# A change to a kernel

A Trainium2 kernel in raw Bass. Each change is traced through the code before it is run; then its result is given, and at the end why.

## The inputs

From the reference program:

~~~python
D_MODEL = 1024
BATCH = 1
SEQ = 256
DEPTH = 2
N_META = 16
BLOCK = 128
PAD = BLOCK - N_META
ROPE_THETA = 10000.0
NORM_EPS = 1e-6
MASK_VALUE = -1e30
MLA_HEADS = 8
MLA_Q_LORA = 256
MLA_KV_LORA = 128
MLA_NOPE = 64
MLA_ROPE = 32
MLA_V = 64
MLA_QK = MLA_NOPE + MLA_ROPE
SB_HEADS = 8
SB_HEAD_DIM = 64
DIFF_HEADS = 4
DIFF_HEAD_DIM = 64
DIFF_V_DIM = 2 * DIFF_HEAD_DIM
N_BRANCHES = 3
MLA_OUT = MLA_HEADS * MLA_V
SB_OUT = SB_HEADS * SB_HEAD_DIM
DIFF_QK = DIFF_HEADS * 2 * DIFF_HEAD_DIM
DIFF_OUT = DIFF_HEADS * DIFF_V_DIM
BRANCH_WIDTH = MLA_OUT + SB_OUT + DIFF_OUT
D_FF = 4 * D_MODEL
IN_SIZES = (MLA_Q_LORA, MLA_KV_LORA, MLA_ROPE,
            SB_OUT, SB_OUT, SB_OUT,
            DIFF_QK, DIFF_QK, DIFF_OUT,
            N_BRANCHES * D_MODEL)
IN_COLS = sum(IN_SIZES)
MOBA_HEAD_DIM = 128
MOBA_HEADS = D_MODEL // (2 * MOBA_HEAD_DIM)
MOBA_BLOCK = 256
MOBA_TOPK = 3
MOBA_QBLOCK = 32
GLA_DV = 128
GLA_HEADS = D_MODEL // (2 * GLA_DV)
GLA_DK = GLA_DV // 2
def setup_inputs(seed=0):
    out = dict(first_inputs(seed))
    for name, value in second_inputs(seed + 1).items():
        if name != "x":
            out[name + "_2"] = value
    return out
def setup_inputs(seed=0):
    import zlib
    import numpy as np
    out = dict(_drawn_inputs(seed))
    spreads = {}
    factors = {'mla_cq_norm_g': 8.0,
     'mla_ckv_norm_g': 6.136,
     'mla_q_norm_g': 8.0,
     'mla_k_norm_g': 7.693,
     'diff_q_norm_g': 3.447,
     'diff_k_norm_g': 3.57,
     'diff_out_norm_g': 3.11,
     'gate_b': 6.011,
     'rpe_bias_2': 10.772,
     'ev_gk_b_2': 8.0,
     'ev_norm_2': 27.923,
     'od_a_log_2': 3.989,
     'od_norm_2': 34.313}
    for name, (base, spread) in spreads.items():
        noise = np.random.default_rng([zlib.crc32(name.encode()), seed]).standard_normal(out[name].shape)
        drawn = base * np.exp(spread * noise) if base else spread * noise
        out[name] = __import__('jax').numpy.asarray(drawn.astype(out[name].dtype))
    for name, factor in factors.items():
        out[name] = (out[name] * factor).astype(out[name].dtype)
    return out
~~~

## The kernel

This version passes the check below. Parts that the changes do not touch are left out, as marked.

~~~python
import math
from contextlib import contextmanager
import numpy as np
import concourse.bass as bass
from concourse import mybir
F32 = mybir.dt.float32
ALU = mybir.AluOpType
ACT = mybir.ActivationFunctionType
AX = mybir.AxisListType.X
P = 128
D = 1024
DC = D // P
SEQ = 256
META = 16
T = META + SEQ
DEPTH = 2
EPS = 1e-6
LN_EPS = 1e-5
NEG = -1e30
TILES = [(0, META), (META, P), (META + P, P)]
Q2, Q1, Q0 = (0, T), (T, META + P), (T + META + P, META)
SW = T + META + P + META
SEGS = [(2, Q2), (1, Q1), (0, Q0)]
MLA_H, NOPE, ROPE, MV, MQK = 8, 64, 32, 64, 96
SB_H, SB_D = 8, 64
DF_H, DF_D = 4, 64
NE, TOPK, NG = 64, 6, 8
ROUTED_SCALE = 2.5
ALPHA = float((2 * DEPTH) ** 0.25)
CH = 64
WSLOT = 2048
BIG = 1e30
GROUP = 32
FOUR, HALVES, MOST = (0, 1, 2, 3), (0, 0, 1, 1), (0, 0, 0, 1)
BODY = (HALVES, FOUR, MOST, MOST, HALVES)
BODIES = 5
UNITS = 1 + len(BODY) * BODIES + 1
MORE_TABLES, SHARED_UP, SHARED_DOWN = 2, 3, 4
NOV = SEQ * TOPK // (GROUP + 1)
NU = UNITS + NOV // 2 + 2
RING = 12
OUTSIDE = 512
def rpe_bucket(dist):
    exact = 16
    d = np.maximum(dist, 1).astype(np.float32)
    large = exact + (np.log(d / exact) / math.log(2048 / exact) * 16).astype(np.int32)
    return np.where(dist < exact, dist, np.minimum(large, 31))
def rope_table(d):
    inv = np.exp(-math.log(10000.0) * (2.0 * np.arange(d // 2, dtype=np.float32) / d)).astype(np.float32)
    out = np.zeros((2, P, 3, d // 2), np.float32)
    for t, (t0, n) in enumerate(TILES):
        ang = (np.arange(t0, t0 + n, dtype=np.float32)[:, None] * inv[None]).astype(np.float32)
        out[0, :n, t], out[1, :n, t] = np.cos(ang), np.sin(ang)
    return out
def unit_kind(u):
    return HALVES if u in (0, UNITS - 1) else BODY[(u - 1) % len(BODY)]
def groups():
    n_first, n_most, n_half = 4, 2 * BODIES, 4 * BODIES
    ranks = {"first": iter(range(n_first)), 3: iter(range(n_first, n_first + n_most)),
             2: iter(range(n_first + n_most, n_first + n_most + n_half)), 1: iter(range(n_first + n_most + n_half, NE))}
    out = []
    for u in range(UNITS):
        kind = unit_kind(u)
        rank = {}
        for g, x in enumerate(kind):
            if x not in rank:
                rank[x] = next(ranks["first" if u < 2 else kind.count(x)])
            out.append((u, x, rank[x], g - kind.index(x)))
    return out
def shape_constants():
    c = {}
    i = np.arange(P)
    c["ident"] = np.eye(P)
    c["ones"] = np.ones((P, P))
    am, sm = np.zeros((P, SW)), np.zeros((P, SW))
    rs = np.ones((P, SW))
    for t, (o, w) in SEGS:
        q = TILES[t][0] + i[:, None]
        k = np.arange(w)[None]
        am[:, o:o + w] = k <= q
        sm[:, o:o + w] = k < q
        rs[:, o + w - 1] = 0
    c["causal_add"] = np.where(am > 0, 0.0, NEG)
    c["strict_neg"] = -sm
    c["strict_add"] = np.where(sm > 0, 0.0, NEG)
    c["scan_keep"] = rs
    for n, d in (("mla", ROPE), ("df", DF_D)):
        tab = rope_table(d)
        c[n + "_cos"], c[n + "_sin"] = tab[0].reshape(P, -1), tab[1].reshape(P, -1)
    k = np.arange(2 * P)[None]
    c["mb_add"] = np.concatenate([np.where(k[:, :P] <= i[:, None], 0.0, NEG), np.where(k <= i[:, None] + P, 0.0, NEG)], 1)
    same = (i[:, None] // CH) == (i[None] // CH)
    c["cum"] = same & (i[:, None] <= i[None])
    c["chunk_ones"] = same
    lev = []
    for s in range(6):
        b = 1 << s
        lev.append((i[:, None] // (2 * b) == i[None] // (2 * b)) & (i[:, None] % (2 * b) < b) & (i[None] % (2 * b) >= b))
    by_chunk = lambda m: np.concatenate([m[:CH, :CH], m[CH:, CH:]])
    c["levelT"] = np.concatenate([by_chunk(m) for m in lev], 1)
    c["chunk_cum"], c["chunk_ident"] = by_chunk(c["cum"]), by_chunk(c["ident"])
    c["gla_causalT"] = (i[:, None] % CH) <= np.arange(CH)[None]
    gk = np.ones((P, SEQ))
# ... lines 104 to 125 left out
    at, out = 0, {}
# ... lines 127 to 130 left out
CONST_W = [("ident", P), ("ones", P), ("causal_add", SW), ("strict_neg", SW), ("strict_add", SW), ("scan_keep", SW),
# ... lines 132 to 147 left out
def dense_parts():
    def wide(name, index, c0, n, rows=D, step=256, r0=0):
# ... lines 150 to 164 left out
    shared = [wide(f"sh_w_{n}_2", L, 0, 1) if n != "down" else wide("sh_w_down_2", L, 0, 1, 256, D)
# ... lines 166 to 175 left out
def slot_of(w):
    k, n = w.shape[0] // P, w.shape[1]
    out = np.zeros((P, WSLOT), w.dtype)
    out[:, 0:k * n] = w.reshape(k, P, n).transpose(1, 0, 2).reshape(P, k * n)
    return out
class Done:
    def __init__(self, nc, name, known):
        self.sem, self.n, self.known = nc.alloc_semaphore(name), 0, known.get(name, {})
        self.at, self.turns, self.loop = {}, {}, None
    def up(self, instruction, *what):
        instruction.then_inc(self.sem, 1)
        self.n += 1
        if what:
            self.at[what] = self.n
        return self.n
    def mark(self, *what):
        self.at[what] = self.n
    def of(self, *what):
        return self.known.get(what, 1)
# ... lines 195 to 197 left out
        what, i = self.loop
        return self.n + self.turns_of(*what) * i
    def turns_of(self, *what):
        return self.known.get(("turns",) + what, 1)
class Ring:
    def __init__(self, mem, depth, ready):
        self.mem, self.depth, self.ready = mem, depth, ready
    def slot(self, n, k, w):
        return self.mem[:, n % self.depth, 0:k * w].rearrange("p (k w) -> p k w", k=k)
    def landed(self, n):
        return self.ready[n % self.depth], 16 * (n // self.depth + 1)
# ... lines 209 to 217 left out
def build(nc, io, out_ap, known):
# ... lines 219 to 222 left out
    RTR, GKW, RPE = sb("RTR", [P, DEPTH, DC, NE], F32), sb("GKW", [16, 256], F32), sb("RPE", [32, 4], F32)
# ... lines 224 to 233 left out
    ARENA_N = 19608
    AR = sb("AR", [P, ARENA_N], F32)
    WD, WM = sb("wdense", [P, 4, WSLOT], F32), sb("wmoe", [P, 6, WSLOT], F32)
# ... lines 237 to 239 left out
    dense = Ring(WD, 4, [nc.alloc_semaphore(f"dense_landed{s}") for s in range(4)])
    experts_landed = [[nc.alloc_semaphore(f"experts_landed{r}_{L}") for r in range(RING)] for L in range(DEPTH)]
# ... lines 242 to 250 left out
    dense_at = known.get("dense_at", {})
# ... lines 252 to 259 left out
    def area(at, *dims):
        n = int(np.prod(dims))
        assert at + n <= ARENA_N, (at, n)
# ... lines 263 to 275 left out
    def ps(*what):
        return PS[:, bank_of.get(what, 0), :]
    ident, ones = cst("ident"), cst("ones")
    ONE = EPSC[:, 2:3]
    S = SEQ
# ... lines 281 to 283 left out
    CROW = WM[:, ADA + 2, 0:D]
# ... lines 285 to 298 left out
    GATES = [flat(wm_flat[:, 2 * WSLOT:2 * WSLOT + 12 * T], 12 * T, 12), area(A3, 12, T)]
# ... lines 300 to 318 left out
                       (gla, 1), (moba, 1), (gg, 1), (heads, 1), (gg, 1), (moba, 1), (gg, 1), (heads, 1), (moba, 1), (mv, 1),
                       (moba, 1), (mv, 1), (heads, 1), (mv, 1), (moba, 1), (heads, 1), (mv, 1), (moba, 2))
    def odd_order(ba, qkv, silu, qk, p0, p1, v0, v1, gate, gated, chunks, out):
        return in_turn((ba, 1), (qkv, 2), (ba, 1), (qkv, 1), (p0, 1), (p1, 1), (qkv, 1), (silu, 1), (p0, 1), (qkv, 1), (p0, 1),
                       (p1, 1), (silu, 1), (qkv, 1), (p1, 1), (qkv, 2), (silu, 1), (qkv, 1), (silu, 1), (qkv, 3),
                       (silu, 1), (qkv, 1), (silu, 1), (qkv, 3), (silu, 1), (qkv, 1), (silu, 1), (qk, 1), (qkv, 1), (qk, 1),
                       (qk, 1), (qk, 1), (qkv, 1), (qk, 1), (qk, 1), (qk, 1), (qkv, 1), (qk, 1), (qk, 1), (qk, 1),
                       (qkv, 1), (qk, 1), (qk, 1), (qkv, 1), (p0, 1), (p1, 1), (qkv, 1), (p0, 1), (p1, 1), (qkv, 1),
                       (p0, 1), (p1, 1), (silu, 1), (gate, 1), (silu, 1), (silu, 1),
                       (p0, 1), (p1, 1), (silu, 1), (gate, 1), (p0, 1), (p1, 1), (v0, 1),
                       (p0, 1), (p1, 1), (gate, 1), (p0, 1), (p1, 1), (v1, 1), (gate, 1),
                       (p0, 1), (p1, 1), (gate, 1), (p0, 1), (p1, 1), (gate, 1),
                       (p0, 1), (p1, 1), (gate, 1), (p0, 1), (p1, 1), (gate, 1),
                       (p0, 1), (p1, 1), (gated, 1), (p0, 1), (p1, 1), (gated, 1), (p0, 1), (chunks, 1), (p1, 1),
                       (chunks, 2), (out, 1), (chunks, 2), (out, 1), (chunks, 1), (out, 2), (chunks, 2), (out, 1), (chunks, 1), (out, 2),
                       (chunks, 2), (out, 1), (chunks, 1), (out, 5))
    F, RL = area(0, 32, T), area(32 * T, 8, T)
    SQF = area(0, DC, T)
    WA = [WORK[:, SW * j:SW * (j + 1)] for j in range(8)]
    PT0 = [WORK[:, 8 * SW + j * 656:8 * SW + j * 656 + T] for j in range(2)]
    PT1 = [WORK[:, 8 * SW + j * 656 + T:8 * SW + (j + 1) * 656] for j in range(2)]
    E_MIX, E_MQ, E_MK, E_MV = area(0, DC, S), area(2048, 4, S), area(3072, 4, S), area(4096, 2, 512)
    E_GQ, E_GK, E_GV, E_GG = area(5120, 2, S), area(5632, 2, S), area(6144, 2, 512), area(7168, 4, S)
    E_GL, E_RB, E_RPB, E_BIAS = area(8192, S), area(8448, 4, 512), area(10496, 4, P), area(11008, 4, 384)
    E_PB = [area(12544 + 384 * j, 384) for j in range(2)]
    E_PT = [area(8448 + 384 * j, 384) for j in range(4)]
    E_LG, E_BC, E_KE, E_QE, E_KN = [area(14080 + 512 * j, 2, S) for j in range(5)]
    E_DL, E_KNT, E_OG = area(16640, 2, 4), area(16648, 2, S), area(17160, 4, S)
    E_ATM, E_STA = area(18184, 4, 2, CH), area(18696, 2, P)
    skew = nc.dram_tensor("skew", (P, 4, 512), F32, kind="Internal").ap()
    O_MIX, O_GATE, O_KV, O_QC = area(0, DC, S), area(2048, 8, S), area(4096, 16, S), area(8192, 8, S)
    O_BA, O_BETA, O_GD, O_SP, O_EA = (area(10240, 2, 16), area(10272, 2, 8), area(10288, 2, 8), area(10304, 2, 8),
                                     area(10320, 8))
    O_STATE, O_SMALL = area(10328, 8, P), area(11352, 2, 32)
    O_KEEP = 11416
    O_RAW = [wm_flat[:, 10 * DC * P + j * (S + 3):10 * DC * P + (j + 1) * (S + 3)] for j in range(4)]
    O_TILES = [AR[:, O_KEEP + j * DC * P:O_KEEP + (j + 1) * DC * P] for j in range(8)]
    O_TILES += [wm_flat[:, j * DC * P:(j + 1) * DC * P] for j in range(10)]
    O_SQ = [area(4096 + 512 * j, 8, CH) for j in range(2)]
    CHUNKS = [(0, 0), (0, 1), (1, 0), (1, 1)]
    HALF = [slice(0, CH), slice(CH, P)]
    O_Q, O_K, O_V = area(8192, 4, 8, CH), area(4096, 4, 8, CH), area(6144, 4, 8, CH)
    O_FOURS = [x[:, :, 4 * q:4 * q + 4, :] for x in (O_Q, O_K, O_V) for q in range(2)]
    O_HALVES = [area(4 * S * j, 4, 4, CH) for j in range(2)]
    LN_SQ = area(0, DC, S)
    def odd_tiles(t):
        a = O_TILES[9 * t:9 * t + 9]
        long = [x.rearrange("p (h c) -> p h c", h=8) for x in a[0:6]]
        short = [x[:, 512 * j:512 * j + 512].rearrange("p (h c) -> p h c", h=8) for x in a[6:9] for j in range(2)]
        return long + short
    class At:
        def __init__(self):
            self.at = 0
        def get(self, *dims):
            self.at += int(np.prod(dims))
            return area(self.at - int(np.prod(dims)), *dims)
    ar = At()
    M_SC, M_SE, M_WT = ar.get(2, NE), ar.get(2, 72), ar.get(2, NE)
    M_G8, M_GS, M_GM = ar.get(2, 8, 8), ar.get(2, 12), ar.get(2, 8)
    M_M8, M_RP, M_Y = ar.get(2, 8), ar.get(2, 72), ar.get(2, D)
    M_SEL, M_WC = ar.get(2, NE), ar.get(2, 4, 2)
    M_HT, M_EX, M_XG, M_XT = ar.get(2, D), ar.get(2, 2, S), ar.get(DC, P), ar.get(D)
    M_PM, M_PWT, M_IW = ar.get(2, 4, GROUP), ar.get(2, P), ar.get(NU, 2)
    M_RKG, M_WTG = ar.get(2, 4 * NU), ar.get(2, 4 * NU)
    M_TURN, M_RKT, M_ONE = ar.get(2 * S), ar.get(S), ar.get(4 * UNITS)
    M_KEY, M_CMP, M_COL = ar.get(NE), ar.get(NE), ar.get(16)
    M_MORE, M_BELOW, M_RKO = ar.get(4 * (NU - UNITS)), ar.get(4 * (NU - UNITS)), ar.get(S)
    M_NT, M_EVEN, M_ABOVE = ar.get(2), ar.get(NU - UNITS), ar.get(4)
    M_IX = sb("IX", [P, 2], mybir.dt.uint32)
    M_NUM = ar.get(SEQ)
    M_PM1, M_WC1 = ar.get(2, 4, GROUP), ar.get(2, 4, 2)
    tokens = [nc.dram_tensor(f"tokens{L}", (SEQ, D), F32, kind="Internal").ap() for L in range(DEPTH)]
    tokens_stored = [nc.alloc_semaphore(f"tokens_stored{L}") for L in range(DEPTH)]
    numbered = [nc.alloc_semaphore(f"numbered{L}") for L in range(DEPTH)]
    first_numbered = [nc.alloc_semaphore(f"first_numbered{L}") for L in range(DEPTH)]
    tokens_landed = [nc.alloc_semaphore(f"tokens_landed{L}") for L in range(DEPTH)]
    M_HB, M_YE, M_HM = ar.get(2, P), ar.get(2, 512), ar.get(256)
    AHEAD = ARENA_N - 2 * WSLOT
    SHD = area(AHEAD - WSLOT, 2, D)
    SHU = M_Y.rearrange("p t d -> p (t d)")
    shared_up_landed, shared_down_landed = nc.alloc_semaphore("shared_up_landed"), nc.alloc_semaphore("shared_down_landed")
    assert ar.at <= AHEAD - WSLOT, ar.at
    B_GU, B_X, B_D = 4, 5, (6, 7)
    def weights(L, e):
        return [io["experts"][L, e, which] for which in range(3)]
    def ring_slot(r, at):
        if r < 6:
            return WM[:, r]
        if r < 8:
            return AR[:, AHEAD + (r - 6) * WSLOT:AHEAD + (r - 5) * WSLOT]
        return WD[:, (at + r - 8) % dense.depth]
    def gate_up_loads(u, kind):
        return [(which, u, x) for which in range(2) for x in sorted(set(kind))]
    def down_loads(u, kind):
        return [(2, u, x) for x in sorted(set(kind))]
    LOADS = gate_up_loads(0, unit_kind(0)) + [x for u in range(1, UNITS) for x in
                                              gate_up_loads(u, unit_kind(u)) + down_loads(u - 1, unit_kind(u - 1))]
    LOADS += down_loads(UNITS - 1, unit_kind(UNITS - 1))
    MORE_AT = len(LOADS) - 8
    def weights_at(L, e):
        return [io["experts"][L, bass.ds(e, 1), which].rearrange("o p w -> (o p) w") for which in range(3)]
    @contextmanager
    def repeat(engine, done, n, *what):
        before = done.n
        with engine.Fori(0, n) as i:
            done.loop = what, i
            yield i
            done.loop = None
        done.turns[what] = done.n - before
        if isinstance(n, int):
            done.n = before + n * done.turns[what]
    def tensor_program():
        PE, VE, AC = PES[0], VES[0], ACS[0]
        owed, turn, held = [[] for _ in range(8)], [0], []
        uses = [0]
        def reader(j):
            return (VE, AC)[j % 2]
        def mm(out, lhsT, rhs, start=True, stop=True):
            return te.matmul(out, lhsT, rhs, start=start, stop=stop, skip_group_check=True)
        def transposed(out, src):
            n = src.shape[0]
            return te.matmul(out, src, ident[0:n, 0:n], start=True, stop=True, is_transpose=True, skip_group_check=True)
        def bank(what, *readers):
            while turn[0] % 8 in held:
                turn[0] += 1
            b = turn[0] % 8
            turn[0] += 1
            for done, label in owed[b]:
                te.wait_ge(done.sem, done.of(*label))
            owed[b] = [(done, what) for done in readers]
            assert what not in bank_of, what
            bank_of[what] = b
            return PS[:, b, :]
        def take(k, w):
            n = uses[0]
            uses[0] += 1
            te.wait_ge(*dense.landed(n))
            return dense.slot(n, k, w)
        def used(n=None):
            dense_at[uses[0] - 1 if n is None else n] = (PES.index(PE), PE.n)
        def sum_k(out, lhs, rhs, more=True):
            for j, (a, b) in enumerate(zip(lhs, rhs)):
                m = mm(out, a, b, start=j == 0, stop=j == len(lhs) - 1)
            return m
        def column_sums(what, src, width):
            o = bank(what, AC)
            PE.up(sum_k(o[:, 0:width], [ones] * len(src), src), *what)
        def feature_steps(what, src, kc, width, n_slots, readers, fresh=None):
            for s in range(n_slots):
                n, slot = uses[0], take(kc, 256)
                for j in range(2):
                    label = what + (2 * s + j,)
# ... lines 471 to 479 left out
        def token_steps(what, src, kc, tiles, n_slots, readers, step=256, leave=()):
            for s in range(n_slots):
                use, slot = uses[0], take(kc, step)
                for t, (t0, n) in enumerate(tiles):
# ... lines 484 to 497 left out
                    if t == len(tiles) - 1:
                        used(use)
                    yield
        def to_feature(what, TMt, groups, d, readers, leave=()):
# ... lines 502 to 537 left out
        def first_layer(L):
            lo = META if L == DEPTH - 1 else 0
            o = bank(("x square sums", L), AC)
            for c in range(DC):
                if L == 0:
                    te.wait_ge(AC.sem, AC.of("x squared", c // 4))
                elif c % 2 == 0:
                    q = max(2, c // 2)
                    te.wait_ge(AC.sem, AC.of("ff2 squared", L - 1, q % 2) + AC.turns_of("ff2", L - 1) * (q // 2))
                m = mm(o[:, 0:T], ones, SQX[:, c, :], start=c == 0, stop=c == DC - 1)
# ... lines 548 to 650 left out
            def branch_steps(br):
                for s in range(2):
                    slot, use = take(4, 512), uses[0] - 1
                    for j in range(4):
# ... lines 655 to 658 left out
                        if j == 3:
                            used(use)
# ... lines 661 to 697 left out
            def add_square(c):
                te.wait_ge(AC.sem, AC.of("x2 squared", L, c))
                return mm(squares[:, 0:T - lo], ones, SQF[:, c, 0:T - lo], start=c == 0, stop=c == DC - 1)
# ... lines 701 to 709 left out
                    m = mm(o[:, k * P:(k + 1) * P], CA[:, 4 * q + k:4 * q + k + 1].broadcast_to([P, P]), ident)
                PE.up(m, "c by rows", L, q)
            for b in range(8):
                for done, label in owed[b]:
                    te.wait_ge(done.sem, done.of(*label))
                owed[b] = []
            n0 = uses[0]
            per = VE.turns_of("ff1", L)
            with repeat(te, PE, 4, "ff1", L) as i:
                for s in range(4):
                    te.wait_ge(dense.ready[(n0 + s) % 4], 16 * ((n0 + s) // 4 + 1) + 16 * i)
                    slot = dense.slot(n0 + s, DC, 256)
                    for j in range(2):
                        b = 2 * s + j
                        te.wait_ge(VE.sem, VE.of("ff1 squared", L, b) - per + per * i)
                        for k in range(DC):
                            if b == 0:
                                te.wait_ge(VE.sem, VE.of("h2", L, k))
                            m = mm(PS[:, b, lo:T], slot[:, k, j * P:(j + 1) * P], H[:, k, lo:T], start=k == 0, stop=k == DC - 1)
                        PE.up(m, "ff1", L, b)
                    PE.mark("ff1 used", L, s)
            for i in range(4):
                for s in range(4):
                    dense_at[n0 + 4 * i + s] = (0, PE.at[("ff1 used", L, s)] + i * PE.turns[("ff1", L)])
            uses[0] += 16
            n0 = uses[0]
            te.wait_ge(VE.sem, VE.of("ff1 squared", L, 7) + 3 * per)
            per = VE.turns_of("ff2", L)
            with repeat(te, PE, 2, "ff2", L) as i:
                for u in range(2):
                    te.wait_ge(VE.sem, VE.of("ff2 added", L, u) - per + per * i)
                    for s in range(4):
                        te.wait_ge(dense.ready[(n0 + s) % 4], 16 * ((n0 + s) // 4 + 1 + u) + 32 * i)
                        slot = dense.slot(n0 + s, DC, 256)
                        for j in range(2):
                            for k in range(DC):
                                m = mm(PS[:, 2 * u + j, lo:T], slot[:, k, j * P:(j + 1) * P], F[:, 8 * s + k, lo:T],
                                       start=s == 0 and k == 0, stop=s == 3 and k == 7)
                        PE.up(m, "ff2 used", L, u, s)
            for i in range(2):
                for u in range(2):
                    for s in range(4):
                        dense_at[n0 + 8 * i + 4 * u + s] = (0, PE.at[("ff2 used", L, u, s)] + i * PE.turns[("ff2", L)])
            uses[0] += 16
            te.wait_ge(VE.sem, VE.of("ff2 ends", L))
        def layer_norm(what, x, steps):
            o = bank((what, "sums"), VE)
            held.append(bank_of[(what, "sums")])
            def add_sum(c):
                te.wait_ge(VE.sem, VE.of(*x, c))
                return mm(o[:, 0:S], ones, X2[:, c, :], start=c == 0, stop=c == DC - 1)
            for c, _ in enumerate(steps):
                if c > 0:
                    add_sum(c - 1)
            PE.up(add_sum(DC - 1), what, "sums")
            held.clear()
            o = bank((what, "square sums"), AC)
            for c in range(DC):
                te.wait_ge(AC.sem, AC.of(what, "squared", c))
                m = mm(o[:, 0:S], ones, LN_SQ[:, c, :], start=c == 0, stop=c == DC - 1)
            PE.up(m, what, "square sums")
        def norm_heads(what, n, scratch):
            for j in range(n):
                te.wait_ge(AC.sem, AC.of(*what, "squared", j))
                for q in range(2):
                    o = bank(what + ("sums", j, q), AC)
                    PE.up(mm(o, ones, scratch[j % 2][:, 2 * q:2 * q + 2, :]), *what, "sums", j, q)
                yield
        def even_mixer():
            te.wait_ge(VE.sem, VE.of("even h"))
            both = lambda j: reader(j)
            slot = take(DC, 16)
            o = bank(("gl",), VE)
            PE.up(sum_k(o[0:16, 0:S], [slot[:, k, :] for k in range(DC)], [H[:, k, 0:S] for k in range(DC)]), "gl")
            used()
            run(feature_steps(("gq",), H, DC, S, 1, both))
            run(feature_steps(("gk",), H, DC, S, 1, both))
            te.wait_ge(VE.sem, VE.of("even rpe"))
            for h in range(4):
                o = bank(("even rb", h), reader(h))
                PE.up(mm(o, E_RPB[0:32, h, :], cst("bucket_rev", 32)), "even rb", h)
            te.wait_ge(VE.sem, VE.of("gl"))
            def gla():
                for c in range(2):
                    o = bank(("gate rank", c), VE)
                    PE.up(mm(o[:, 0:S], GKW[:, c * P:(c + 1) * P], E_GL[0:16, :]), "gate rank", c)
                yield
                yield
                yield
                te.wait_ge(VE.sem, VE.of("kn"))
                for t in range(2):
                    o = bank(("knt", t), VE)
                    for a in range(2):
                        m = transposed(o[:, a * P:(a + 1) * P], E_KN[:, a, t * P:(t + 1) * P])
                    PE.up(m, "knt", t)
                yield
                for h in range(4):
                    d0 = 64 * (h % 2)
                    o = bank(("gla a", h), VE)
                    for n in range(4):
                        r0, t = 64 * (n % 2), n // 2
                        tok = slice(n * CH, (n + 1) * CH)
                        m = mm(o[r0:r0 + 64, t * CH:(t + 1) * CH], E_KE[d0:d0 + 64, h // 2, tok], E_QE[d0:d0 + 64, h // 2, tok])
                    PE.up(m, "gla a", h)
                    if h % 2:
                        yield
                te.wait_ge(VE.sem, VE.of("gv", 1, 0))
                te.wait_ge(AC.sem, AC.of("gv", 1, 1))
                for h in range(4):
                    te.wait_ge(VE.sem, VE.of("gla a", h))
                    bb = [bank(("gla o", h, r), reader(r)) for r in range(2)]
                    for n in range(4):
                        r0, t = 64 * (n % 2), n // 2
                        m = mm(bb[n % 2][:, t * CH:(t + 1) * CH], E_GV[r0:r0 + 64, t, h * P:(h + 1) * P], E_ATM[r0:r0 + 64, h, t, :])
                        if n >= 2:
                            PE.up(m, "gla o", h, n % 2)
                    if h % 2:
                        yield
                te.wait_ge(VE.sem, VE.of("knt", 1))
                for n in range(4):
                    r0, t = 64 * (n % 2), n // 2
                    tok = slice(n * CH, (n + 1) * CH)
# ... lines 832 to 904 left out
        def odd_mixer():
# ... lines 906 to 922 left out
            def qk_norms():
                for j in range(4):
                    yield
                    te.wait_ge(AC.sem, AC.of("odd qk", "squared", j))
                    for q in range(2):
                        label = ("odd qk", "sums", j, q)
                        o = bank(label, AC)
                        PE.up(mm(o, ones, O_MIX[:, 4 * (j % 2) + 2 * q:4 * (j % 2) + 2 * q + 2, :]), *label)
# ... lines 931 to 1029 left out
            def out():
                for n in range(4):
# ... lines 1032 to 1034 left out
                    PE.up(mm(o, ones, O_SQ[n % 2]), "odd", "sums", n)
# ... lines 1036 to 1043 left out
        def moe_layer(L):
# ... lines 1045 to 1055 left out
            for k in range(DC):
                te.wait_ge(AC.sem, AC.of("moe h", L, k))
                for t in range(2):
                    m = mm(o[t][:, 0:NE], H[:, k, t * P:(t + 1) * P], RTR[:, L, k, :], start=k == 0, stop=k == DC - 1)
# ... lines 1060 to 1087 left out
            for t in range(2):
                mm(o[0:NE, 0:1], M_SEL[:, t, :], ones[:, 0:1], start=t == 0, stop=t == 1)
            for t in range(2):
                m = mm(o[0:NE, NE:2 * NE], ones[:, 0:NE], M_SEL[:, t, :], start=t == 0, stop=t == 1)
# ... lines 1092 to 1098 left out
            mm(o[0:NE, P:2 * P], M_SEL[:, 0, :], ones, stop=False)
# ... lines 1100 to 1117 left out
            def first_x(half):
                o = bank(("first x", L, half), AC)
                for c in range(4):
                    for t in range(2):
                        m = mm(o[:, c * P:(c + 1) * P], M_HT[:, t, (4 * half + c) * P:(4 * half + c + 1) * P],
# ... lines 1123 to 1134 left out
            def gather(half, what):
                for c in range(4):
                    m = transposed(PS[:, B_X, c * P:(c + 1) * P], M_XT[:, (4 * half + c) * P:(4 * half + c + 1) * P])
# ... lines 1138 to 1142 left out
            def gate_up(kind, slots, what, fresh=False):
                for g in range(2):
                    w = [slots(g, x).rearrange("p (k w) -> p k w", k=DC) for x in sorted(set(kind))]
                    for k in range(DC):
                        if fresh and g == 0 and k % 4 == 0:
                            te.wait_ge(AC.sem, AC.of("first x", L, k // 4))
                        for at, n, x in spread(kind):
                            m = mm(PS[at:at + n, B_GU, g * 256:(g + 1) * 256], M_XG[:, k, at:at + n], w[x][:, k, :],
                                   start=k == 0, stop=k == DC - 1)
                    PE.up(m, *what, g)
            def down(kind, slots, what):
                w = [slots(2, x).rearrange("p (k w) -> p k w", k=2) for x in sorted(set(kind))]
                for q in range(2):
                    for f in range(2):
                        for at, n, x in spread(kind):
                            m = mm(PS[at:at + n, B_D[q], :], M_HB[:, f, at:at + n], w[x][:, f, 512 * q:512 * q + 512],
                                   start=f == 0, stop=f == 1)
                    PE.up(m, *what, q)
            def add_up(q, what, first=False):
                for t in range(2):
                    m = mm(PS[:, 2 * t + q, :], M_PWT[:, t, :], M_YE[:, q, :], start=first, stop=False)
                PE.up(m, *what, q)
            def turn_hidden(what):
                for f in range(2):
                    m = transposed(PS[:, B_D[0], f * P:(f + 1) * P], M_HM[:, f * P:(f + 1) * P])
                PE.up(m, *what)
            def slots(u, extra=0):
                def slot(which, x):
                    n = LOADS.index((which, u if which < 2 else u - 1, x))
                    te.wait_ge(experts_landed[L][n % RING], 16 * (n // RING + 1) + extra)
                    return ring_slot(n % RING, free)
# ... lines 1174 to 1185 left out
            def shared_down():
                te.wait_ge(shared_down_landed, 16 * (L + 1))
                for q in range(2):
                    for t in range(2):
                        for k in range(2):
                            m = mm(PS[:, 2 * t + q, :], M_EX[:, 1, k, t * P:(t + 1) * P], SHD[:, k, 512 * q:512 * q + 512], start=False, stop=False)
                PE.up(m, "shared down", L)
            def unit(what, kind, last, slots, landings, at, u):
                PE.at[what + ("added before",)] = PE.n - 1
                te.wait_ge(AC.sem, at(AC, what + ("x1 read before",)))
# ... lines 1196 to 1228 left out
            PE.up(mm(PS[:, B_D[0], 1:2], ones[0:NE, :], M_COL[0:NE, 4:5]), "excess", L)
# ... lines 1230 to 1243 left out
            def last_slot(which, x):
                n = LOADS.index((which, UNITS - 1, x))
                te.wait_ge(experts_landed[L][n % RING], 16 * (n // RING + 1))
                return ring_slot(n % RING, free)
            return turns, lambda: down(HALVES, last_slot, ("last down", L))
        def moe_end(L, turns, last_down):
# ... lines 1250 to 1252 left out
            for q in range(2):
                te.wait_ge(VE.sem, VE.of("last ye", L, q))
                for t in range(2):
                    m = mm(PS[:, 2 * t + q, :], M_PWT[:, t, :], M_YE[:, q, :], start=False, stop=False)
# ... lines 1257 to 1277 left out
        PE, VE, AC = PES[1], VES[1], ACS[1]
# ... lines 1279 to 1281 left out
        PE, VE, AC = PES[2], VES[2], ACS[2]
        moe_end(1, turns, last_down)
    def vector_program():
        PE, VE, AC = PES[0], VES[0], ACS[0]
# ... lines 1286 to 1299 left out
        def even_tokens(what, n_slots, tiles, dst, quarter=None, leave=()):
            for s in range(n_slots):
                for t, (t0, n) in enumerate(tiles):
                    if t in leave:
                        pass
                    elif n == META:
# ... lines 1306 to 1309 left out
                    elif t % 2 == 0:
# ... lines 1311 to 1360 left out
        def ada_part(s, turn, at):
            ve.wait_ge(ada_landed[s], turn)
            for g in range(2):
                w = WM[:, s, D * g:D * g + D]
# ... lines 1365 to 1591 left out
        def layer_norm(what):
            ve.wait_ge(PE.sem, PE.of(what, "sums"))
            own()
            for c in range(DC):
                VE.up(ve.scalar_tensor_tensor(X2[:, c, :], ps(what, "sums")[:, 0:S], -1.0 / D, X2[:, c, :], ALU.mult, ALU.add),
# ... lines 1597 to 1615 left out
        def even_mixer():
            for h in range(4):
                VE.up(ve.tensor_scalar(E_RPB[0:32, h, :], ones[0:32, :], RPE[:, h:h + 1], None, ALU.mult))
# ... lines 1619 to 1739 left out
        def odd_mixer():
# ... lines 1741 to 1767 left out
            def convolved():
                for c in range(24):
# ... lines 1770 to 1776 left out
                    VE.mark("raw read", c)
# ... lines 1778 to 1909 left out
        def moe_layer(L):
# ... lines 1911 to 2013 left out
            ex, hb = M_EX[:, 0], M_EX[:, 1]
# ... lines 2015 to 2051 left out
            def pair(what, p, before, at, u):
# ... lines 2053 to 2059 left out
                VE.up(ve.tensor_tensor(M_HM, M_HM, PS[:, B_GU, 0:256], ALU.mult))
                own()
                VE.up(ve.tensor_tensor(M_HM, M_HM, PS[:, B_GU, 256:512], ALU.mult), *what, "hidden")
# ... lines 2063 to 2066 left out
                if before:
                    for q in range(2):
                        ve.wait_ge(PE.sem, at(PE, what + ("d", q)))
                        VE.up(ve.tensor_copy(M_YE[:, q, :], PS[:, B_D[q], :]), *what, "ye", q)
# ... lines 2071 to 2083 left out
        def moe_end(L, last_weights):
            last_weights()
            VE.mark("last weights", L)
            for q in range(2):
                ve.wait_ge(PE.sem, PE.of("last down", L, q))
                VE.up(ve.tensor_copy(M_YE[:, q, :], PS[:, B_D[q], :]), "last ye", L, q)
# ... lines 2090 to 2114 left out
        PE, VE, AC = PES[1], VES[1], ACS[1]
# ... lines 2116 to 2118 left out
        PE, VE, AC = PES[2], VES[2], ACS[2]
        moe_end(1, last_weights)
    def scalar_program():
        PE, VE, AC = PES[0], VES[0], ACS[0]
        Copy, Exp, Ln, Square, Abs, Sigmoid = ACT.Copy, ACT.Exp, ACT.Ln, ACT.Square, ACT.Abs, ACT.Sigmoid
# ... lines 2124 to 2151 left out
        def norm_rope(what, TMt, d, work, L, between=iter(())):
# ... lines 2153 to 2174 left out
        def first_layer(L):
            lo = META if L == DEPTH - 1 else 0
            inverse_root(("x", L), ("x square sums", L), T, D)
# ... lines 2178 to 2291 left out
            inverse_root(("x2", L), ("x2 square sums", L), T - lo, D)
# ... lines 2293 to 2305 left out
        def layer_norm(what, dst, gain, shift, *label):
# ... lines 2307 to 2310 left out
            AC.up(act(ST[:, 0:S], ps(what, "square sums")[:, 0:S], Ln, EPSC[:, 1:2], 1.0 / D), what, "square sums")
# ... lines 2312 to 2402 left out
        def odd_mixer():
# ... lines 2404 to 2421 left out
            def raw():
                for c in range(24):
                    if c < 4:
                        ac.wait_ge(VE.sem, VE.of("raw padded"))
                    else:
                        ac.wait_ge(VE.sem, VE.of("raw read", c - 4))
                    copy(("odd qkv", c), O_RAW[c % 4][:, 3:], ps("odd qkv", c)[:, 0:S])
                    yield
            def silu():
                for j, z in enumerate(fours):
                    if j in (2, 3):
                        ac.wait_ge(VE.sem, VE.of("silu", j - 2))
                    elif j > 3:
                        ac.wait_ge(VE.sem, VE.of("odd qk normed", j - 2))
                    ac.wait_ge(VE.sem, VE.of("raw read", 4 * j + 3))
# ... lines 2437 to 2512 left out
        def moe_layer(L):
# ... lines 2514 to 2517 left out
            for t in range(2):
                for q in range(2):
                    copy(("ht", L, t, q), M_HT[:, t, 512 * q:512 * q + 512], ps("ht", L, t, q))
# ... lines 2521 to 2523 left out
            def x_half(half, label, bank):
                AC.up(act(M_XG[:, 4 * half:4 * half + 4, :], bank.rearrange("p (c s) -> p c s", c=4), Copy), *label)
# ... lines 2526 to 2529 left out
            AC.up(act(M_EX[:, 0], ps("shared gate", L).rearrange("p (f s) -> p f s", f=2), Sigmoid), "shared sigmoid", L)
            def pair(what, at):
                AC.at[what + ("x1 read before",)] = AC.n - (0 if what == ("unit", L, 0) else 1)
                AC.at[what + ("turned before",)] = AC.n
                ac.wait_ge(PE.sem, at(PE, what + ("gu", 1)))
                AC.up(act(M_HM, PS[:, B_GU, 0:256], Sigmoid), *what, "sigmoid")
# ... lines 2536 to 2539 left out
                AC.up(act(M_HB, PS[:, B_D[0], 0:2 * P].rearrange("p (f s) -> p f s", f=2), Copy), *what, "hb")
# ... lines 2541 to 2573 left out
        PE, VE, AC = PES[1], VES[1], ACS[1]
# ... lines 2575 to 2577 left out
        PE, VE, AC = PES[2], VES[2], ACS[2]
        moe_end(1)
    def gpsimd_program():
        PE, VE, AC = PES[0], VES[0], ACS[0]
# ... lines 2582 to 2599 left out
        def moe_layer(L):
            PE, VE, AC = PES[L], VES[L], ACS[L]
            for t in range(2):
                po.wait_ge(AC.sem, AC.of("ht", L, t, 1))
                po.dma_start(tokens[L][t * P:(t + 1) * P], M_HT[:, t, :]).then_inc(tokens_stored[L], 16)
            POS.up(po.memset(M_XT, 0.0), "tokens zeroed", L)
            po.wait_ge(POS.sem, POS.of("tokens zeroed", L))
            po.wait_ge(tokens_stored[L], 32)
            def fetch(column):
                po.indirect_dma_start(M_XT, None, tokens[L],
# ... lines 2610 to 2626 left out
    def sync_program():
        loads = [0]
        def load(count):
            for n in range(loads[0], loads[0] + count):
                if n >= dense.depth:
                    epoch, use = dense_at.get(n - dense.depth, (0, 1))
                    sp.wait_ge(PES[epoch].sem, use)
                rows, columns = DENSE[n][3], DENSE[n][5]
                size = rows // P * columns
                sp.dma_start(WD[:, n % dense.depth, 0:size], io["dense"][n, :, 0:size]).then_inc(dense.ready[n % dense.depth], 16)
# ... lines 2637 to 2640 left out
        def tables():
            for j in range(2):
                sp.dma_start(X[:, 4 * j:4 * j + 4, :], io["xT"][:, 4 * j:4 * j + 4, :]).then_inc(x_loads[j], 16)
            load(2)
            sp.dma_start(CST[:, 2 * P:CONST_N], io["const"][:, 2 * P:]).then_inc(table_loads, 16)
            sp.dma_start(ROWS[:], io["rows"].partition_broadcast(P)).then_inc(table_loads, 16)
            load(2)
            sp.dma_start(RTR[:], io["router"]).then_inc(later_loads, 16)
            sp.dma_start(GKW[:], io["ev_gk_w2_2"][0]).then_inc(later_loads, 16)
            sp.dma_start(RPE[:], io["rpe_bias_2"]).then_inc(later_loads, 16)
        def first_layer(L):
            VE = VES[0]
            if L == 0:
                tables()
            load(38 if L else 34)
            for i in range(4):
                load(4)
                if i == 0:
                    sp.wait_ge(VE.sem, VE.of("h2", L))
                    if L == DEPTH - 1:
                        sp.dma_start(CST[:, LATE:LATE + LATE_N], io["late"]).then_inc(later_loads, 16)
                else:
                    sp.wait_ge(VE.sem, VE.of("ff1 ada", L) + VE.turns_of("ff1", L) * (i - 1))
                ada_load(L, i, 0)
            for i in range(4):
                load(4)
                if i == 0:
                    sp.wait_ge(VE.sem, VE.of("ff1 ends", L))
                else:
                    sp.wait_ge(VE.sem, VE.of("ff2 ada", L, (i - 1) % 2) + VE.turns_of("ff2", L) * ((i - 1) // 2))
                ada_load(L, i, 4)
        def even_mixer():
            load(13)
        def odd_mixer():
            load(19)
        def moe_layer(L, count, mixer_ends):
            PE, VE = PES[L], VES[L]
            at = loads[0] + count - 4
            up, down = io["dense"][UP_AT + L], io["dense"][DOWN_AT + L]
            def fill(n, src):
                sp.dma_start(ring_slot(n % RING, at), src).then_inc(experts_landed[L][n % RING], 16)
            def entry(at):
                return sp.value_load(EIDI[0:1, bass.ds(at, 1)], min_val=0, max_val=NE - 1)
            def used(which, x, label):
                return PE.of(*label, *(("gu", which) if which < 2 else ("d", 1)))
            n = 0
            for which, u, x in gate_up_loads(0, HALVES) + gate_up_loads(1, HALVES)[0:2]:
                fill(n, weights(L, 2 * u + x)[which])
                n += 1
            load(count)
            mixer_ends()
            while n < len(LOADS):
                which, u, x = LOADS[n]
                if n == 10:
                    sp.dma_start(SHD.rearrange("p k w -> p (k w)"), down).then_inc(shared_down_landed, 16)
                    sp.wait_ge(PE.sem, PE.of("router", L))
                    sp.dma_start(SHU, up).then_inc(shared_up_landed, 16)
                    sp.wait_ge(VE.sem, VE.of("by group", L))
                if n == MORE_AT:
                    break
                src = weights(L, 2 * u + x)[which] if u < 2 else weights_at(L, entry(4 * u + unit_kind(u).index(x)))[which]
                if n >= RING:
                    w0, u0, x0 = LOADS[n - RING]
                    sp.wait_ge(PE.sem, used(w0, x0, ("unit", L, u0 + (w0 == 2))))
                elif n >= 8:
                    epoch, use = dense_at.get(at + n - 8, (0, 1))
                    sp.wait_ge(PES[epoch].sem, use)
                fill(n, src)
                n += 1
            n = MORE_AT
            per = PE.turns_of("more", L)
            sp.wait_ge(VE.sem, VE.of("entries", L))
            turns = sp.value_load(NTI[0:1, L:L + 1], min_val=1, max_val=1 + NOV // 2)
            before = [used(w0, x0, ("unit", L, u0 + (w0 == 2))) for w0, u0, x0 in LOADS[MORE_AT - RING:MORE_AT]]
            with sp.Fori(0, turns) as i:
                for j, (which, u, x) in enumerate(gate_up_loads(UNITS - 1, HALVES) + down_loads(UNITS - 2, HALVES)):
                    src = weights_at(L, entry(i * 4 + (4 * u + 2 * x)))[which]
                    sp.wait_ge(PE.sem, before[j] + per * i + (i >= 1) * max(0, used(which, x, ("more", L)) - per - before[j]))
                    fill(n + j, src)
            for x in range(2):
                src = weights_at(L, entry(turns * 4 + (4 * (UNITS - 2) + 2 * x)))[2]
                sp.wait_ge(PE.sem, before[6 + x])
                fill(n + 6 + x, src)
            sp.wait_ge(PE.sem, PE.of("more", L, "d", 1) - per + per * turns)
        for L in range(DEPTH):
            first_layer(L)
        even_mixer()
        sp.wait_ge(VES[0].sem, VES[0].of("modulations"))
        moe_layer(0, 5, lambda: sp.wait_ge(VES[0].sem, VES[0].of("even mix")))
        load(2)
        sp.wait_ge(PES[1].sem, PES[1].of("last down", 0, 1))
        odd_mixer()
        sp.wait_ge(PES[1].sem, PES[1].of("odd o", 1, 1, 1))
        moe_layer(1, 1, lambda: None)
        for c in range(0, DC, 2):
            sp.wait_ge(ACS[2].sem, ACS[2].of("finished", c + 1))
            sp.dma_start(out_ap[:, c:c + 2, :], X2[:, c:c + 2, :]).then_inc(stored, 16)
        sp.wait_ge(stored, 16 * DC // 2)
    tensor_program()
    vector_program()
    scalar_program()
    gpsimd_program()
    sync_program()
    counts = {done.sem.name: {**done.at, **{("turns",) + what: n for what, n in done.turns.items()}}
              for done in PES + VES + ACS + [POS]}
    counts["dense_at"] = dense_at
    return counts
def columns(a):
    return np.ascontiguousarray(a).reshape(-1, P).T
def kernel(**inputs):
    import concourse.bacc as bacc
    from concourse.bass_utils import run_bass_kernel_spmd
    get = {k: np.asarray(v) for k, v in inputs.items()}
    arrays = {}
    c = shape_constants()
    arrays["const"] = np.concatenate([c[n] for n, _ in CONST_W], 1)
    arrays["late"] = np.concatenate([c[n] for n, _ in LATE_W], 1)
    arrays["cols"] = np.ascontiguousarray(np.concatenate([columns(get[n]) for n, _ in COL_W], 1))
    arrays["rows"] = np.concatenate([get[n].reshape(-1) for n, _ in ROW_W])
    tokens = np.concatenate([get["meta_tokens"], get["x"][0]], 0)
    arrays["xT"] = np.ascontiguousarray(tokens.T.reshape(DC, P, T).transpose(1, 0, 2))
    arrays["dense"] = np.stack([slot_of(get[name][i][r0:r0 + rows, c0:c0 + n]) for name, i, r0, rows, c0, n in DENSE])
    arrays["ada"] = np.ascontiguousarray(get["ada_w_2"].transpose(0, 2, 1).reshape(DEPTH, 24, 2, P, D).transpose(0, 1, 3, 2, 4)
                                         .reshape(DEPTH, 24, P, WSLOT))
    arrays["experts"] = np.stack([[[slot_of(get[f"moe_w_{n}_2"][L, e]) for n in ("gate", "up", "down")] for e in range(NE)]
                                  for L in range(DEPTH)])
    arrays["router"] = np.ascontiguousarray(get["moe_router_w_2"].reshape(DEPTH, DC, P, NE).transpose(2, 0, 1, 3))
    for n in ("rpe_bias_2", "ev_gk_w2_2"):
        arrays[n] = np.ascontiguousarray(get[n])
# ... lines 2770 to 2779 left out
    return np.ascontiguousarray(y.transpose(2, 1, 0).reshape(1, SEQ, D))
~~~

## The check

Each version is built for the chip and then run in the instruction-level simulator with its race detector on. The run must end, and the outputs must be finite and agree with the reference within bounds. A version can fail by a data race, a semaphore race, a deadlock, NaN or inf, wrong values, a read of memory that it has not written, or a refusal by the build. The simulator fills memory that was never written with NaN and refuses most reads of bytes that still belong to an earlier tile.

## Change 1, to the kernel above

~~~diff
--- before.py
+++ after.py
@@ -38,7 +38,7 @@
 MORE_TABLES, SHARED_UP, SHARED_DOWN = 2, 3, 4
 NOV = SEQ * TOPK // (GROUP + 1)
 NU = UNITS + NOV // 2 + 2
-RING = 12
+RING = 13
 OUTSIDE = 512
 def rpe_bucket(dist):
     exact = 16
@@ -377,7 +377,8 @@
     M_G8, M_GS, M_GM = ar.get(2, 8, 8), ar.get(2, 12), ar.get(2, 8)
     M_M8, M_RP, M_Y = ar.get(2, 8), ar.get(2, 72), ar.get(2, D)
     M_SEL, M_WC = ar.get(2, NE), ar.get(2, 4, 2)
-    M_HT, M_EX, M_XG, M_XT = ar.get(2, D), ar.get(2, 2, S), ar.get(DC, P), ar.get(D)
+    M_HT, M_XG, M_XT = ar.get(2, D), ar.get(DC, P), ar.get(D)
+    M_EX, M_YE = M_HT[:, 0].rearrange("p (h f s) -> p h f s", h=2, f=2), M_HT[:, 1].rearrange("p (q w) -> p q w", q=2)
     M_PM, M_PWT, M_IW = ar.get(2, 4, GROUP), ar.get(2, P), ar.get(NU, 2)
     M_RKG, M_WTG = ar.get(2, 4 * NU), ar.get(2, 4 * NU)
     M_TURN, M_RKT, M_ONE = ar.get(2 * S), ar.get(S), ar.get(4 * UNITS)
@@ -392,8 +393,8 @@
     numbered = [nc.alloc_semaphore(f"numbered{L}") for L in range(DEPTH)]
     first_numbered = [nc.alloc_semaphore(f"first_numbered{L}") for L in range(DEPTH)]
     tokens_landed = [nc.alloc_semaphore(f"tokens_landed{L}") for L in range(DEPTH)]
-    M_HB, M_YE, M_HM = ar.get(2, P), ar.get(2, 512), ar.get(256)
-    AHEAD = ARENA_N - 2 * WSLOT
+    M_HB, M_HM = ar.get(2, P), ar.get(256)
+    AHEAD = ARENA_N - 3 * WSLOT
     SHD = area(AHEAD - WSLOT, 2, D)
     SHU = M_Y.rearrange("p t d -> p (t d)")
     shared_up_landed, shared_down_landed = nc.alloc_semaphore("shared_up_landed"), nc.alloc_semaphore("shared_down_landed")
@@ -404,9 +405,9 @@
     def ring_slot(r, at):
         if r < 6:
             return WM[:, r]
-        if r < 8:
+        if r < 9:
             return AR[:, AHEAD + (r - 6) * WSLOT:AHEAD + (r - 5) * WSLOT]
-        return WD[:, (at + r - 8) % dense.depth]
+        return WD[:, (at + r - 9) % dense.depth]
     def gate_up_loads(u, kind):
         return [(which, u, x) for which in range(2) for x in sorted(set(kind))]
     def down_loads(u, kind):
@@ -2702,8 +2703,8 @@
                 if n >= RING:
                     w0, u0, x0 = LOADS[n - RING]
                     sp.wait_ge(PE.sem, used(w0, x0, ("unit", L, u0 + (w0 == 2))))
-                elif n >= 8:
-                    epoch, use = dense_at.get(at + n - 8, (0, 1))
+                elif n >= 9:
+                    epoch, use = dense_at.get(at + n - 9, (0, 1))
                     sp.wait_ge(PES[epoch].sem, use)
                 fill(n, src)
                 n += 1
~~~

### Trace

1. The hunks, in order.
- Hunk 1: `RING` goes from 12 to 13. It affects `experts_landed`, `n % RING`, `n // RING` and `LOADS[n - RING]`.
- Hunk 2: the own storage of `M_EX` (1024 floats) goes. `M_EX` becomes a view of `M_HT[:, 0]` and `M_YE` a view of `M_HT[:, 1]`. Later arena areas shift.
- Hunk 3: the own storage of `M_YE` goes. `AHEAD` becomes `ARENA_N - 3 * WSLOT`, and `SHD` moves with it.
- Hunk 4: `ring_slot` gives slots 6..8 to AR and 9..12 to WD.
- Hunk 5: the dense-slot wait begins at n = 9 and uses index `at + n - 9`.

2. Does the arena assertion hold? NOV = 1536 // 33 = 46, UNITS = 27, NU = 27 + 23 + 2 = 52. The running sum in floats:
- SC, SE, WT 400; the G row 168, giving 568; M8, RP, Y 2208, giving 2776; SEL, WC 144, giving 2920.
- HT, XG, XT 4096, giving 7016; PM, PWT, IW 616, giving 7632; RKG, WTG 832, giving 8464.
- TURN, RKT, ONE 876, giving 9340; KEY, CMP, COL 144, giving 9484; MORE, BELOW, RKO 456, giving 9940; NT, EVEN, ABOVE 31, giving 9971.
- NUM 256, giving 10227; PM1, WC1 272, giving 10499; HB, HM 512, giving 11011.
`AHEAD` is 19608 - 6144 = 13464, so the bound `AHEAD - WSLOT` is 11416. 11011 fits. `AR` keeps its size, so SBUF does not grow. Two more semaphores are allocated, 26 ring semaphores in all. The Trainium skill (the big picture page) gives 256 per core; the kernel's whole total is not printed.

3. Are the view shapes right? `M_HT[:, 0]` is [P, 1024], split h=2, f=2, s=256. `M_EX[:, 0]` is [P, 2, 256], as the Sigmoid act writes from a bank rearranged `p (f s)` with f=2. `M_EX[:, 1, k, t*P:(t+1)*P]` is [P, 128]. `M_HT[:, 1]` as q=2, w=512 serves `M_YE[:, q, :]`. All stay in SBUF with unit step, so the operands stay legal.

4. Are ring slots disjoint? Slot 6 covers 13464 to 15512, slot 7 to 17560, slot 8 to 19608. `SHD` covers 11416 to 13464. Slots 9..12 map to `(at + 0..3) % 4`, four different WD slots. Loads 9..12 wait for dense uses at..at+3, the last four, because `at = loads[0] + count - 4`. n = 12 is below 13, so it takes the `elif`. n = 13 reuses slot 0 and waits for the use of LOADS[0]. The wait and the address agree.

5. Can the deeper ring break the `more` loop? MORE_AT leaves eight loads: four gate/up, two down of unit 25, two down of unit 26. `before` takes thirteen entries, and entry j is LOADS[MORE_AT - 13 + j], exactly the earlier user of that slot. Eight successive n values modulo 13 are distinct. Each of slots j = 0..5 is filled once a turn, and j = 6, 7 are filled once after the loop. The first landing count is `16 * (n // RING + 1)` on both the filling and waiting sides. The reader waits are derived from the same `LOADS.index`, so no count is stale. A deeper ring moves each reuse wait one load earlier, which cannot form a new cycle.

6. Do the loads into AR now hit mixer data? At L = 0, `SHD` covers parts of `E_BIAS` (11008 to 12544) and `E_PB` (12544 to 13312), and slot 6 covers `E_LG` and parts of its neighbours. `sp.wait_ge(VES[0].sem, VES[0].of("even mix"))` stands before loads 6 onward and before the `SHD` load at n = 10. At L = 1, `SHD` covers O_TILES 0 and 1, which belong to `odd_tiles(0)`. Sync waits for `("odd o", 1, 1, 1)` first, whose label names the second token tile. The last readers of those tiles are in omitted lines, but the named points come at the mixers' ends; no fault is shown here.

7. Areas behind `M_HT` shift down by 1024, and `M_HB` and `M_HM` by 2048. `M_XT` is now 5992 to 7016, and its memset on GpSimd follows the wait for `("ht", L, t, 1)`, thus after mixer outputs. `M_HB` and `M_HM` now lie in 10499 to 11011, inside `O_STATE`, but are written in the units after the router and first gather. No early user is printed.

8. Who still reads `M_HT` when its bytes take the new names? Scalar writes it in `copy(("ht", L, t, q), M_HT[...], ...)`. TensorE reads it in `first_x`: `mm(o[...], M_HT[:, t, ...], ...)`. GpSimd reads it by `po.dma_start(tokens[L][t * P:(t + 1) * P], M_HT[:, t, :]).then_inc(tokens_stored[L], 16)`.
The first writer under a new name is Scalar: `AC.up(act(M_EX[:, 0], ps("shared gate", L)..., Sigmoid), "shared sigmoid", L)`.
Against `first_x`: Scalar's `x_half` reads those banks, and its definition stands ahead of the Sigmoid; its calls are in omitted lines. An order through the `first x` labels is plausible.

9. Against the store DMA: what orders the Sigmoid write after the DMA has read `M_HT[:, 0]`? Its completion is `tokens_stored[L]`. The printed wait is `po.wait_ge(tokens_stored[L], 32)`, which holds GpSimd only. The Sigmoid depends on TensorE's shared gate, and this does not depend on the store. So none of these waits covers it.

10. Could an indirect path close it? GpSimd fetches rows after the store, so a TensorE wait on `tokens_landed` would carry the order. The fetched rows in `M_XT` go through `gather` into `B_X`. For unit 0, however, `AC.at[what + ("x1 read before",)] = AC.n - 0`, and `unit` opens with `te.wait_ge(AC.sem, at(AC, what + ("x1 read before",)))`. Scalar's count there already includes the shared sigmoid. Unit 0 takes its rows from `first_x`, so the unit gathers follow the Sigmoid. A fetched row therefore cannot order the Sigmoid through them. Another path through `numbered` or `first_numbered` would have to sit in omitted lines; their names suggest index readiness towards GpSimd, the wrong direction.

11. Is time alone enough? The Scalar wait before the store orders only the copy before the DMA. The Trainium skill (DMA page) says the completion semaphore at its full increment is the ordering an author has. Before the change `M_EX` had separate bytes at 4968, so no such wait was needed. Now the write of 512 floats of `M_HT[:, 0]` needs one, and the diff adds none.

12. `M_EX[:, 1]` comes later, in the other half of `M_HT[:, 0]`. It is used by `shared_down`. `M_YE` is written after `("d", q)` of a unit, with `if before:`. By then a gather may have carried the order. `M_YE` and `M_EX` are in different halves of `M_HT`, so they do not disturb each other.

13. Weighing: space, slot arithmetic, landing counts and shapes close. The remaining fault is the Sigmoid write to `M_EX[:, 0]` over `M_HT[:, 0]` while the store to `tokens[L]` has no printed order before it. It arises first in layer 0, and values may be right in the usual timing, but the race detector would report it. The forecast is a data race, limited by omitted Scalar and GpSimd lines that might hold a wait.

Verdict before the run: it fails with a data race (chance of passing: 35 in 100).

### Result

The version failed with a data race.

~~~text
RaceCondition: Single-core race (core 0)
WRITE(AR) without proper synchronization with prior op READ(AR) that updates tokens_stored0 to 16, but this WRITE only waited on tokens_stored0 >= 0. The prior op is SDMA packets on SWDGE queue 0 (qPoolDynamic) engines 0,1,2,3,4,5,6,7,8,9,10,11,12,13,14,15 (#9 on engine 0).
Prior Instruction I-17794 :  PL DMACopy wait:S[ac_done0]>=536 out=[dt.float32@tokens0_set:[[1024, 128], [1, 1024]]] in=[dt.float32@AR_set+2920:[[19608, 128], [1, 1024]]] queue=qPoolDynamic mode=Copy oob_is_err=True cce_op=AluOpType.bypass single_packet=False ant_dge_precooked=False  update:S[tokens_stored0]+=16
Current Instruction I-16882 : ACT Activation wait:S[pe_done0]>=589 out=[dt.float32@AR_set+2920:[[19608, 128], [1, 512]]] in=[dt.float32@PS_set+1024:[[4096, 128], [1, 512]], 0, 1, 0] func=ActivationFunctionType.Sigmoid  update:S[ac_done0]++1
~~~

## Trying a fix

Steps 9 and 10 found it: the ACT write at AR+2920 waits on pe_done0>=589 and tokens_stored0 >= 0, not the DMA's completion. Separately, with 13 slots `LOADS[191]` occupies slot 9, `WD[:, at % 4]`; Sync's `load(2)` overwrites it before waiting for `last down`. Both orders are missing.

~~~diff
--- before.py
+++ after.py
@@ -2529,4 +2529,5 @@
                 x_half(half, ("first x", L, half), ps("first x", L, half))
             ac.wait_ge(PE.sem, PE.of("shared gate", L))
+            ac.wait_ge(tokens_stored[L], 32)
             AC.up(act(M_EX[:, 0], ps("shared gate", L).rearrange("p (f s) -> p f s", f=2), Sigmoid), "shared sigmoid", L)
             def pair(what, at):
@@ -2729,6 +2730,6 @@
         sp.wait_ge(VES[0].sem, VES[0].of("modulations"))
         moe_layer(0, 5, lambda: sp.wait_ge(VES[0].sem, VES[0].of("even mix")))
+        sp.wait_ge(PES[1].sem, PES[1].of("last down", 0, 1))
         load(2)
-        sp.wait_ge(PES[1].sem, PES[1].of("last down", 0, 1))
         odd_mixer()
         sp.wait_ge(PES[1].sem, PES[1].of("odd o", 1, 1, 1))
~~~

Both stores complete before Scalar reuses their source, and later writers of `M_EX[:, 1]` and `M_YE` likely inherit that order. The stores need only the earlier `ht` copies, so no cycle appears. Sync now refills WD after the last down product; the odd weights are likely taken only afterwards. Counts stay unchanged. The remaining risk is an order broken by the shifted arena or larger AR ring in left-out lines, mostly in layer 1. Chance of passing: 77 in 100.

The patched version passed the check.

The run confirms that the patched version passes; it was not run on a chip. The new wait in Scalar cures the reported race and keeps the 13 slots and shared bytes. The patch gives up any overlap of the Sigmoid with the stores, and of the first two odd-mixer weight loads with the last down product. The `load(2)` swap closes a gap that the code shows, but no run tested that hunk alone. That the later writers of `M_EX[:, 1]` and `M_YE` inherit the order of the stores, and that the odd weights are taken only after the last down product, rests on left-out lines and on the pass of the whole patch.

## Why change 1 failed

The rule is in the DMA page of the Trainium skill: a DMA is finished only at its full semaphore increment. Before the change `M_EX` had its own storage at 4968, so the Sigmoid needed no such wait.

A chip has the same gap. If the Sigmoid lands first, half of each of the first 128 stored rows is wrong, and GpSimd fetches these rows later. How often this would happen was not run.

The trace in hindsight. The forecast was right, and steps 9 to 11 decided it. Step 7 is false in "`M_HB` and `M_HM` by 2048": `M_HB` goes from 11523 to 10499, which is 1024, and only `M_HM` moves 2048, from 12803 to 10755. The result settles the doubt of step 10: no omitted line orders the Sigmoid after the store. Step 12 guessed that a gather covers `M_YE` over `M_HT[:, 1]`; in the patched version the wait stands before the Sigmoid and asks for both stores. Steps 4 and 5 checked the slots among the expert loads, but not against Sync's later `load(2)`, which refills the same WD bytes: with 12 slots the last two loads sat in slots 10 and 11, away from it. Step 13 is therefore false where it says that the slot arithmetic closes and calls the Sigmoid write the remaining fault. Steps 6, 7, 8 and 10 lean on omitted lines.

To carry over. When a buffer becomes a view of another to save space, list every reader of the old bytes, DMA stores included, and find the wait by which the new writer's engine learns, directly or through another engine, that each has completed. A wait on the issuing queue alone does not hold another engine. When a ring's depth changes, recount also which slots its last loads leave in use for whoever fills the memory next.
